# A change to a kernel

A Trainium2 kernel in raw Bass. Each change is traced through the code before it is run; then its result is given, and at the end why.

## The inputs

From the reference program:

~~~python
D_MODEL = 2048
BATCH = 1
SEQ = 256
DEPTH = 2
MIX_WIDTH = D_MODEL
A_HEAD_DIM = 64
A_WIDTH = 3 * D_MODEL // 8
A_Q_HEADS = A_WIDTH // A_HEAD_DIM
A_KV_HEADS = A_Q_HEADS // 3
A_GROUP = A_Q_HEADS // A_KV_HEADS
A_KV_WIDTH = A_KV_HEADS * A_HEAD_DIM
WINDOW = 128
ATTN_BLOCK = 128
ROPE_THETA = 500000.0
ROT_DIM = A_HEAD_DIM // 4
B_WIDTH = D_MODEL // 4
B_CONV_WIDTH = 31
C_HEAD_DIM = 128
C_HEADS = (MIX_WIDTH - A_WIDTH - B_WIDTH) // C_HEAD_DIM
C_WIDTH = C_HEADS * C_HEAD_DIM
C_CONV_WIDTH = 4
CHUNK = 64
EPS = 1e-6
MAX_POS_OFFSET = 4096
COL_SPLITS = (A_WIDTH, A_KV_WIDTH, A_KV_WIDTH, A_WIDTH,
              2 * B_WIDTH, B_WIDTH,
              3 * C_WIDTH, C_HEADS, C_HEADS, C_WIDTH)
IN_COLS = sum(COL_SPLITS)
EXPAND = 2
D_INNER = EXPAND * D_MODEL
PLE_DIM = 256
N_MIXERS = 2
POOL_WINDOWS = (2, 4, 8, 16)
N_POOL_GROUPS = len(POOL_WINDOWS)
POOL_GROUP_DIM = D_INNER // N_POOL_GROUPS
LRU_HEADS = 16
LRU_BLOCK = D_INNER // LRU_HEADS
CONV_WIDTH = 4
def setup_inputs(seed=0):
    out = dict(first_inputs(seed))
    for name, value in second_inputs(seed + 1).items():
        if name != "x":
            out[name + "_2"] = value
    return out
def setup_inputs(seed=0):
    import zlib
    import numpy as np
    out = dict(_drawn_inputs(seed))
    spreads = {}
    factors = {'norm_w': 2.894,
     'q_norm_w': 8.0,
     'k_norm_w': 8.0,
     'sinks': 18.051,
     'b_conv_b': 5.075,
     'b_ln_w': 8.0,
     'b_ln_b': 8.0,
     'b_pw_b': 6.482,
     'c_onorm_w': 5.056,
     'conv_b_2': 26.952,
     'lru_ba_2': 194.001,
     'lru_bx_2': 64.0,
     'g_ple_in_2': 32.84,
     'g_pre_2': 6.934,
     'g_post_2': 8.0,
     'pool_b_2': 8.0,
     'pool_scale_2': 8.0,
     'lru_wa_2': 4.732,
     'g_ple_out_2': 8.0}
    for name, (base, spread) in spreads.items():
        noise = np.random.default_rng([zlib.crc32(name.encode()), seed]).standard_normal(out[name].shape)
        drawn = base * np.exp(spread * noise) if base else spread * noise
        out[name] = __import__('jax').numpy.asarray(drawn.astype(out[name].dtype))
    for name, factor in factors.items():
        out[name] = (out[name] * factor).astype(out[name].dtype)
    return out
~~~

## The kernel

This version passes the check below. Parts that the changes do not touch are left out, as marked.

~~~python
import numpy as np
import concourse.bass as bass
from concourse import mybir
from contextlib import ExitStack
F32 = mybir.dt.float32
F32R = mybir.dt.float32r
I32 = mybir.dt.int32
ALU = mybir.AluOpType
ACT = mybir.ActivationFunctionType
AX = mybir.AxisListType
T = 256
NRAW = 5
# ... lines 13 to 100 left out
def const_columns():
    i = np.arange(128)
    c = {}
    c["ident"] = np.eye(128)
# ... lines 105 to 107 left out
    up = lambda m: ((i[:, None] // m) == (i[None, :] // m)) & ((i[:, None] % m) < m // 2) & ((i[None, :] % m) >= m // 2)
# ... lines 109 to 115 left out
    c["ones"] = np.ones((128, 128))
    c["eps"] = np.full((128, 1), 1e-6)
    c["zero"] = np.zeros((128, 1))
    inv = np.float32(500000.0) ** (-np.arange(0, 16, 2, dtype=np.float32) / np.float32(16))
    c["invf"] = np.broadcast_to(inv, (128, 8))
    for g, w in enumerate((2, 4, 8, 16)):
# ... lines 122 to 124 left out
CHAN = ["norm_w", "b_conv_w", "b_conv_b", "b_ln_w", "b_ln_b", "b_pw_b", "c_conv_w", "c_onorm_w", "g_pre_2",
        "pool_b_2", "pool_scale_2", "conv_w_2", "conv_b_2", "lru_ba_2", "lru_bx_2", "lru_L_2", "g_ple_in_2"]
ROW = ["q_norm_w", "k_norm_w", "sinks", "c_a_log", "c_dt_bias"]
SHAPE = {"norm_w": (2, 2048), "b_conv_w": (2, 31, 512), "b_conv_b": (2, 512), "b_ln_w": (2, 512), "b_ln_b": (2, 512),
         "b_pw_b": (2, 512), "c_conv_w": (2, 4, 2304), "c_onorm_w": (2, 128), "g_pre_2": (2, 2048),
         "pool_b_2": (1, 4096), "pool_scale_2": (1, 4096), "conv_w_2": (1, 4, 4096), "conv_b_2": (1, 4096),
# ... lines 131 to 137 stand in the diff
    const = const_columns()
    for name in table_order():
        at[name] = n
        n += const[name].shape[1] if name in const else int(np.prod(SHAPE[name])) // (128 if name in CHAN else 1)
# ... lines 142 to 149 left out
    def up(self, name, *key, by=1):
        self.count[name] = self.count.get(name, 0) + by
        if not self.final:
            assert not key or (name, key) not in self.at, (name, key)
            self.at[name, key] = self.count[name]
        return self.sem[name], by
    def to(self, name, *key):
        return self.sem[name], self.at[name, key] if self.final else 1
# ... lines 158 to 168 left out
    def wait_ge(self, sem, value):
        if self.seen.get(id(sem), 0) < value:
            self.seen[id(sem)] = value
            self.e.wait_ge(sem, value)
def rest(n):
    for _ in range(n):
        yield
def sides_of():
# ... lines 177 to 186 left out
    def begin(g, first=False):
        active.insert(0 if first else len(active), g)
        return g
    return begin, pump, finish
def program(nc, wall, tab, pos_d, pT_d, xin, xT_d, gpost_d, gplo_d, xsave, out):
    chunks = plan()
    NCH = len(chunks)
    AT, NT = column_table()
    split_at = [c for c in range(NCH) if chunks[c][0] in SPLIT]
    split_no = {c: s for s, c in enumerate(split_at)}
# ... lines 197 to 202 stand in the diff
        W = ctx.enter_context(nc.sbuf_tensor("W", [128, NRAW, SLOT], F32))
        WL = nc.alloc_sbuf_tensor_at("WL", [128, NRAW, SLOT], F32R, offset=nc.sbuf_base - 4 * NRAW * SLOT)
        WH = ctx.enter_context(nc.sbuf_tensor("WH", [128, NSPL, SLOT], F32R))
# ... lines 206 to 210 left out
        q_at = nc.sbuf_base - 4 * NQ
        def over(name, off, shape, dt=F32):
            return nc.alloc_sbuf_tensor_at(name, shape, dt, offset=q_at + 4 * off)
        X = over("X", 10240, [128, 2, 2048])
        Y = over("Y", 0, [128, 16, 256])
        X0 = over("X0", 0, [128, 16, 256])
        SQ0 = over("SQ0", 4096, [128, 16, 256])
        O = over("O", 0, [128, 2, 2048])
        YS = over("YS", 4096, [128, 8, 2, 256], F32R)
        YH, YL = (YS[:, :, k, :] for k in range(2))
        YC = over("YC", 4096, [128, 4, 2, 256], F32R)
        D = over("D", 14336, [128, 8, 2, 256], F32R)
        DH, DL = (D[:, :, k, :] for k in range(2))
        E = over("E", 14336, [128, 2, 2048])
        PS = ctx.enter_context(nc.psum_tensor("PS", [128, 4096], F32))
        K = Signals(nc, ctx)
        up, to = K.up, K.to
        def tb(name, off=0, n=1):
            return TB[:, AT[name] + off:AT[name] + off + n]
        def tbl(name, n=128):
            return TB[:, AT[name]:AT[name] + n]
        def row(name, l):
            w = SHAPE[name][1]
            return TB[:, AT[name] + l * w:AT[name] + (l + 1) * w]
        def sc(off, n):
            assert off + n <= NQ - 4096, (off, n)
            return Q[:, 4096 + off:4096 + off + n]
# ... lines 238 to 251 left out
        def sums(g, b, k):
            v = PS[:, 2048 * (g % 2) + 1024 * b:2048 * (g % 2) + 1024 * b + 1024]
            return v.rearrange("p (i k t) -> p i k t", i=2, k=2)[:, :, k, :]
        def sbank(*key):
# ... lines 256 to 262 stand in the diff
        gs = SM[:, 128:512]
        sm = SM[:, 512:640]
# ... lines 265 to 278 stand in the diff
        SQX = sc(5120, 512)
        ACC = QA[:, 2560:3584].rearrange("p (m c) -> p m c", m=4)
        GP, GL, JUNK = Q[:, 8192:10240], Q[:, 18432:20480], Q[:, 20480:20992]
        JUNK2 = Q[:, 20992:21504]
        PT = Q[:, 21760:22272].rearrange("p (k t) -> p k t", k=2)
        PTL = over("PTL", 21760, [128, 2, 256], F32R)
        PTH = nc.alloc_sbuf_tensor_at("PTH", [128, 2, 256], F32R, offset=q_at - 4 * 512)
        ZT = Q[:, 8192:10240].rearrange("p (i c) -> p i c", i=8)
        PU, PA, PB = (Q[:, 18432 + 1088 * k:19520 + 1088 * k].rearrange("p (i c) -> p i c", i=4) for k in range(3))
        RAWL = Q[:, 14336:15372].rearrange("p (i c) -> p i c", i=4)
        UCS = (Q[:, 15372:16396], Q[:, 20512:21536])
# ... lines 290 to 295 stand in the diff
        ng = SM[:, 672:704]
        LEVELS = (4, 8, 16, 32, 64, 128)
        def rb(n):
            return RBT[:, :].unsqueeze(1).to_broadcast([128, n, 256])
# ... lines 300 to 308 left out
        for c, ch in enumerate(chunks):
            count[ch[0], ch[1]] = c
        za_end = {}
        for c, (name, l, k0, nk, c0, n) in enumerate(chunks):
# ... lines 313 to 315 left out
        lru_end = max(c for c, ch in enumerate(chunks) if ch[0] == "w_in_2" and ch[1] == 1)
        pool_end = max(c for c, ch in enumerate(chunks) if ch[0] == "w_in_2" and ch[1] == 0)
# ... lines 318 to 321 left out
        for c, (name, l, k0, nk, c0, n) in enumerate(chunks):
# ... lines 323 to 329 left out
        def sync(e, w):
            K_slot = [0]
            off = 0
            for c, (name, l, k0, nk, c0, n) in enumerate(chunks):
                if c == NP + 4:
                    e.dma_start(TB[:, NM:], tab[:, NM:]).then_inc(*up("tab", by=16))
                if c == NP:
                    e.dma_start(TB[:, NH:NM], tab[:, NH:NM]).then_inc(*up("near", by=16))
# ... lines 338 to 344 left out
                if c == 0:
                    e.dma_start(TB[:, 0:NH], tab[:, 0:NH]).then_inc(*up("head", by=16))
# ... lines 347 to 354 left out
        def tensor(e, w):
# ... lines 356 to 358 left out
            def mm(o, l, r, start=True, stop=True):
                return e.matmul(o, l, r, start=start, stop=stop, skip_group_check=True)
# ... lines 361 to 380 left out
            class Group:
# ... lines 382 to 386 left out
                def feed(self, kts=None, col=0, half=None, hi_first=False):
                    c = here["c"]
                    name, l, k0, nk, c0, n = chunks[c]
                    if c in split_no:
                        s = split_no[c] % NSPL
                        hi, lo = (v[:, i, 0:nk * n].rearrange("p (k n) -> p k n", k=nk)
# ... lines 393 to 401 left out
                    for kl, kt in enumerate(kts):
# ... lines 403 to 415 left out
                        for n_p, (wt, s) in enumerate(passes):
# ... lines 417 to 419 left out
                            first = self.done == 0 and n_p == 0
# ... lines 421 to 444 left out
                def halves(self, l):
                    c = here["c"]
                    name, _, k0, nk, c0, n = chunks[c]
                    hi, lo = (v[:, i, 0:nk * n].rearrange("p (k n) -> p k n", k=nk)
                              for v, i in ((WH, split_no[c] % NSPL), (WL, c % NRAW)))
                    w.wait_ge(*to("lo", c))
                    for j in range(2):
                        for kl in range(nk):
                            x = self.src(k0 + kl)
                            for n_p, (wt, s) in enumerate(((lo, x[:, 0]), (hi, x[:, 1]), (hi, x[:, 0]))):
                                i = mm(self.bank[j][:, 0:n], s[:, 128 * j:128 * j + 128], wt[:, kl], start=False,
# ... lines 456 to 470 left out
            def turn(n, i, *ready):
# ... lines 472 to 475 left out
                for t in range(2):
                    if n >= 3 and i == 0:
                        w.wait_ge(*(to(*ready) if t else to("x_v", "first", ready[1], ready[2])))
                    for k, b in zip((4 * i, 4 * i + 2), both):
                        for j in range(2):
                            c = 128 * (k + j)
                            o = e.transpose(b[:, 256 * j + 128 * t:256 * j + 128 * t + 128], X[:, t, c:c + 128], ident)
                        if t:
                            o.then_inc(*up("norm_p", n, k))
            def first_opening():
# ... lines 486 to 491 left out
                w.wait_ge(*to("norm_v", 0, "sq"))
                for k in range(2):
                    o = mm(b[:, 0:256], ones, SQ0[:, k, :], start=(k == 0), stop=(k == 1))
                o.then_inc(*up("norm_p", 0, "rb"))
                g.all()
            def factors():
# ... lines 498 to 500 left out
                for t in range(2):
                    o = e.transpose(b[:, 128 * t:128 * t + 128], RBT[:, 128 * t:128 * t + 128], ident)
                o.then_inc(*up("norm_p", 0, "sm"))
            def opening(n, *steps, mode="cm"):
                def factors():
# ... lines 506 to 508 left out
                    mm(b[:, 0:256], ones, SM[:, 704:960]).then_inc(*up("norm_p", n, "rb"))
# ... lines 510 to 517 left out
            def decays(l):
# ... lines 519 to 521 left out
                mm(b[:, 0:12], tbl("cum"), gs[:, 12:24])
                mm(b[:, 16:28], ones, gs[:, 12:24], start=False).then_inc(*up("dn_p", l, "gc"))
                for k in range(3):
                    b = side(("dn", l, "eg", k), ("dn_v", l, "di", k), ("dn_a", l, "eg", k))
                    for j in range(4):
                        u = 4 * k + j
                        i = mm(b[:, 128 * j:128 * j + 128], gs[:, 12 + u:13 + u].to_broadcast([128, 128]),
                               tbl("cum"), start=(j == 0))
# ... lines 530 to 540 stand in the diff
                    for j in range(4):
                        u = 4 * k + j
                        i = mm(b[:, 128 * j:128 * j + 128], gs[:, u:u + 1].to_broadcast([128, 128]), ident,
                               start=(j == 0))
                    i.then_inc(*up("dn_p", l, "bt", k))
                yield from rest(8)
                for k in range(3):
                    for which, rhs_ in (("kk", KB), ("kq", CQ)):
                        b = side(("dn", l, which, k), ("dn_v", l, which, k))
                        w.wait_ge(*to("dn_v", l, "kb", 2))
                        for j in range(4):
                            us = slice(128 * (4 * k + j), 128 * (4 * k + j) + 128)
                            i = mm(b[:, 128 * j:128 * j + 128], CK[:, us], rhs_[:, us], start=(j == 0))
# ... lines 554 to 556 left out
                lo, hi = slice(0, 64), slice(64, 128)
                def blocks(k):
                    for u in range(6 * k, 6 * k + 6):
                        for r, rows in enumerate((lo, hi)):
# ... lines 561 to 563 left out
                def by_head(r, u):
                    c = 384 * r + 64 * (u // 2)
                    return (lo, hi)[u % 2], slice(c, c + 64)
                for k in range(2):
                    b = side(("dn", l, "tu", k), ("dn_a", l, "tu", k))
                    w.wait_ge(*to("dn_v", l, "uu", 1 + k))
                    for rows, at, near, wide, first in blocks(k):
                        i = mm(b[rows, at], UU[rows, wide], ident[rows, rows], start=first)
# ... lines 572 to 575 left out
                for src, which in ((CV, "tv"), (CK, "tk")):
                    for k in range(3):
                        b = side(("dn", l, which, k), ("dn_v", l, which, k))
                        for j in range(4):
                            us = slice(128 * (4 * k + j), 128 * (4 * k + j) + 128)
                            i = e.transpose(b[:, 128 * j:128 * j + 128], src[:, us], ident)
                        i.then_inc(*up("dn_p", l, which, k))
                    yield from rest(2)
                def upper_of_lower(m):
                    for k in range(2):
                        b = side(("dn", l, "tr", m, k), ("dn_a", l, "u", m, k))
                        if m == 64:
                            for rows, at, near, wide, first in blocks(k):
                                i = mm(b[rows, at], TC[rows, near], ident[rows, rows], start=first)
                        else:
                            rows = (lo, hi)[k]
                            for q in range(6):
                                i = e.transpose(b[:, 64 * q:64 * q + 64], TC[rows, 128 * q:128 * q + 128],
                                                ident[rows, rows])
                        i.then_inc(*up("dn_p", l, "tr", m, k))
                for m in LEVELS[:-1]:
# ... lines 597 to 602 left out
                    if m == 4:
                        for k in range(2):
                            for rows, at, near, wide, first in blocks(k):
                                i = mm(bs[k][rows, at], DS[rows, wide], TC[rows, near], start=first)
                            i.then_inc(*up("dn_p", l, "x", m, k))
                    else:
                        for q in range(6):
                            for k, rows in enumerate((lo, hi)):
                                for u in (2 * q, 2 * q + 1):
                                    wide = slice(128 * u + 64 * k, 128 * u + 64 * k + 64)
                                    i = mm(bs[k][(lo, hi)[u % 2], 64 * q:64 * q + 64], DS[rows, wide],
# ... lines 614 to 623 left out
                    for u in range(12):
                        for r, rows in enumerate((lo, hi)):
                            if m == 4:
                                i = mm(bs[u // 6][rows, 64 * (u % 6):64 * (u % 6) + 64],
# ... lines 628 to 631 left out
                            else:
                                held, there = by_head(r, u)
                                i = mm(bs[u % 2][rows, 64 * (u // 2):64 * (u // 2) + 64], UC[held, there],
# ... lines 635 to 639 left out
                for k in range(2):
                    b = side(("dn", l, "x", 128, k), ("dn_v", l, "x", 128, k))
                    for u in range(6 * k, 6 * k + 6):
                        i = mm(b[hi, 64 * (u % 6):64 * (u % 6) + 64], DS[lo, 128 * u + 64:128 * u + 128],
# ... lines 644 to 647 left out
                for k in range(2):
# ... lines 649 to 651 left out
                    for u in range(6 * k, 6 * k + 6):
                        i = mm(b[lo, 64 * (u % 6):64 * (u % 6) + 64], XC[hi, 64 * u:64 * u + 64],
                               UU[hi, 128 * u + 64:128 * u + 128], start=(u % 6 == 0))
# ... lines 655 to 657 left out
                for k in range(3):
                    b = side(("dn", l, "uv", k), ("dn_a", l, "uv", k))
                    for j in range(4):
                        us = slice(128 * (4 * k + j), 128 * (4 * k + j) + 128)
                        i = mm(b[:, 128 * j:128 * j + 128], UU[:, us], RV[:, us], start=(j == 0))
                    i.then_inc(*up("dn_p", l, "uv", k))
                for k in range(2):
                    b = side(("dn", l, "wk", k), ("dn_a", l, "wk", k))
                    for h in range(3 * k, 3 * k + 3):
                        us = slice(256 * h + 128, 256 * h + 256)
                        i = mm(b[:, 128 * (h % 3):128 * (h % 3) + 128], RW[:, us], UU[:, us], start=(h % 3 == 0))
# ... lines 669 to 673 left out
                for k in range(2):
                    b = side(("dn", l, "kv", k), ("dn_a", l, "s", k))
                    for h in range(3 * k, 3 * k + 3):
                        i = mm(b[:, 128 * (h % 3):128 * (h % 3) + 128], KD[:, of(0, h)], U2[:, of(0, h)],
                               start=(h % 3 == 0))
                    i.then_inc(*up("dn_p", l, "kv", k))
                for k in range(2):
                    b = side(("dn", l, "o", 0, k), ("dn_a", l, "o", 0, k))
                    for h in range(3 * k, 3 * k + 3):
                        i = mm(b[:, 128 * (h % 3):128 * (h % 3) + 128], U2[:, of(0, h)], DI[:, of(0, h)],
# ... lines 684 to 687 left out
                for k in range(2):
                    b = side(("dn", l, "ws", k), ("dn_v", l, "vn", k))
                    for h in range(3 * k, 3 * k + 3):
                        i = mm(b[:, 128 * (h % 3):128 * (h % 3) + 128], WT[:, of(1, h)], SS[:, 128 * h:128 * h + 128],
# ... lines 692 to 695 left out
                for k in range(2):
                    b = side(("dn", l, "o", 1, k), ("dn_a", l, "o", 1, k))
                    for h in range(3 * k, 3 * k + 3):
                        o = b[:, 128 * (h % 3):128 * (h % 3) + 128]
                        hs = slice(128 * h, 128 * h + 128)
# ... lines 701 to 711 stand in the diff
                w.wait_ge(*to("cf_v", l, "taps"))
                for m in range(4):
                    i = mm(b[:, 0:256], ones, ACC[:, m, :], start=(m == 0), stop=(m == 3))
# ... lines 715 to 717 left out
                w.wait_ge(*to("cf_a", l, "sq"))
                for m in range(4):
                    i = mm(b[:, 0:256], ones, CFT[:, 256 * m:256 * m + 256], start=(m == 0), stop=(m == 3))
                i.then_inc(*up("cf_p", l, "var"))
                yield
            def attention(l):
# ... lines 724 to 729 left out
                for k in range(5):
                    b = side(("at", l, "qt", k), ("at_a", l, "qt", k))
                    for j in range(2):
                        n = 2 * k + j
                        for t in range(2):
                            src = q4[:, t, 2 * n:2 * n + 2, :].rearrange("p a d -> p (a d)") if n < 6 else \
                                kr[:, t, n - 6, :, :].rearrange("p r d -> p (r d)")
                            i = e.transpose(b[:, 256 * j + 128 * t:256 * j + 128 * t + 128], src, ident)
                    i.then_inc(*up("at_p", l, "qt", k))
                yield from rest(3)
                def scores(q):
                    w.wait_ge(*to("at_a", l, "qt", 4))
                    for h in range(4 * q, 4 * q + 4):
                        b = side(("at", l, "s", h), ("at_v", l, "s", h))
                        b0 = 64 * (h % 2)
                        mm(b[:, 0:128], qt[b0:b0 + 64, h // 2, 0:128], kt2[b0:b0 + 64, h // 3, 0:128])
                        mm(b[:, 128:384], qt[b0:b0 + 64, h // 2, 128:256], kt2[b0:b0 + 64, h // 3, 0:256],
                           start=False).then_inc(*up("at_p", l, "s", h))
                def turned(q):
                    w.wait_ge(*to("at_v", l, "p", q))
                    for n in range(3 * q, 3 * q + 3):
                        b = side(("at", l, "turn", n), ("at_a" if n % 2 else "at_v", l, "turn", n))
                        for j in range(4):
                            u = 4 * n + j
                            i = e.transpose(b[:, 128 * j:128 * j + 128], AP_[:, 128 * u:128 * u + 128], ident)
# ... lines 755 to 771 left out
                for n in range(3):
                    b = side(("at", l, "av", n), ("at_v", l, "av", n))
                    for j in range(2):
                        for q in range(2):
# ... lines 776 to 778 left out
                            mm(o[:, 0:128], av[:, 0, vs], s3[:, h, 0:128], start=(j == 0))
                            mm(o[:, 128:256], av[:, 0, vs], s3[:, h, 128:256], start=False, stop=False)
                            i = mm(o[:, 128:256], av[:, 1, vs], s3[:, h, 256:384], start=False)
                    i.then_inc(*up("at_p", l, "av", n))
                yield
            def block1(l):
# ... lines 785 to 794 left out
                dc = begin(decays(l), first=True)
# ... lines 796 to 926 left out
        def scalar(e, w):
# ... lines 928 to 930 left out
            def act(o, a, f, *sig, lag=0, **k):
                if len(past) > lag:
                    w.wait_ge(*past[-1 - lag])
                sig = sig or ("step_a",)
                e.activation(o, a, f, **k).then_inc(*up(*sig))
                past.append((K.sem[sig[0]], K.count[sig[0]]))
            def lnexp():
                e.preload_act_table_set(LNEXP)
            def high(c):
# ... lines 940 to 945 left out
                e.activation(WH[:, s % NSPL, 0:m], W[:, c % NRAW, 0:m], ACT.Copy).then_inc(*up("hi", c))
# ... lines 947 to 967 left out
            def rstd(sid, o):
                w.wait_ge(*to("norm_v", "sum", sid))
                act(o, SM[:, 8:10], ACT.Ln, scale=1.0 / 2048, bias=tb("eps"))
                act(o, o, ACT.Exp, "norm_a", "rstd", sid, scale=-0.5, bias=0.0)
            def first_sums(dst, g, *ready):
                for r in ready:
                    w.wait_ge(*to(*r))
                for b in range(2):
                    act(dst(b), sums(g, b, 0), ACT.Copy, *(("ev_a", g) if b else ()), lag=b)
# ... lines 977 to 981 left out
            gain = {0: AT["norm_w"], 1: AT["norm_w"] + 16, 2: AT["g_pre_2"], 3: AT["g_ple_in_2"],
                    4: AT["g_pre_2"] + 16, 5: AT["g_ple_in_2"] + 16}
            def turned(n, k, dst, *name):
                w.wait_ge(*to("norm_p", n, k))
                for j in range(2):
                    act(dst[:, k + j, :], sbank("norm", n, k)[:, 256 * j:256 * j + 256], ACT.Copy,
# ... lines 988 to 993 left out
            def entry(n):
                def upper_of(k, after):
                    w.wait_ge(*to("chunk", free_h[n, after]))
                    act(HH[:, k:k + 2, :], XT[:, k:k + 2, :], ACT.Copy, "norm_a", n, "hh", k + 1)
# ... lines 998 to 1026 left out
            def taps(l, i, n, g):
# ... lines 1028 to 1031 left out
                for m in range(4 * i, 4 * i + n):
                    wk = AT["c_conv_w"] + 72 * l + 54 + m
                    act(CT[:, m, :], RAW[:, m, 3:259], ACT.Copy,
# ... lines 1035 to 1038 left out
            def decays(l, g4):
                w.wait_ge(*to("ev_v", g4))
                act(gs[:, 84:96], gs[:, 120:132], ACT.Tanh, "dn_a", l, "th", scale=0.5, bias=0.0)
                act(gs[:, 24:30], row("c_a_log", l), ACT.Exp, "dn_a", l, "ea", scale=1.0, bias=0.0)
# ... lines 1043 to 1050 left out
                for k in range(3):
                    cs = slice(512 * k, 512 * k + 512)
                    w.wait_ge(*to("dn_v", l, "di", k))
                    act(heads(EG)[:, 2 * k:2 * k + 2, 1, :], quad(sbank("dn", l, "eg", k))[:, 1::2, :], ACT.Exp,
                        "dn_a", l, "eg", k, scale=1.0, bias=0.0, lag=2 if k else 0)
# ... lines 1056 to 1062 stand in the diff
                for k in range(6):
                    w.wait_ge(*to("dn_p", l, "ss", k))
                    act(rn[:, 512 * k:512 * k + 512], sbank("dn", l, "ss", k), ACT.Ln, "dn_a", l, "ln", k,
                        scale=1.0, bias=tb("eps"), lag=min(k, 3))
                act(rn, rn, ACT.Exp, "dn_a", l, "rn", scale=-0.5, bias=0.0)
                yield from rest(11 + 7 + 4)
                for k in range(2):
                    w.wait_ge(*to("dn_p", l, "tu", k))
                    act(TC[:, 384 * k:384 * k + 384], sbank("dn", l, "tu", k)[:, 0:384], ACT.Copy, "dn_a", l, "tu", k,
# ... lines 1072 to 1074 left out
                for m in LEVELS:
                    yield
                    if 4 < m < 128:
                        for k in range(2):
                            w.wait_ge(*to("dn_p", l, "tr", m // 2, k))
                            act(UC[:, 384 * k:384 * k + 384], sbank("dn", l, "tr", m // 2, k)[:, 0:384], ACT.Copy,
                                "dn_a", l, "u", m // 2, k, lag=k)
                    if m == 128:
                        for k in range(2):
                            w.wait_ge(*to("dn_p", l, "tr", 64, k))
                            for r in range(2):
                                act(corner(UU, r, r)[:, 6 * k:6 * k + 6, :],
                                    six(sbank("dn", l, "tr", 64, k)[64 * r:64 * r + 64, :]), ACT.Copy,
# ... lines 1088 to 1090 left out
                for k in range(3):
                    w.wait_ge(*to("dn_p", l, "uv", k))
                    act(U2[:, 512 * k:512 * k + 512], sbank("dn", l, "uv", k), ACT.Copy, "dn_a", l, "uv", k,
                        lag=k)
                for k in range(2):
                    w.wait_ge(*to("dn_p", l, "wk", k))
                    act(heads(WT)[:, 3 * k:3 * k + 3, 1, :], three(sbank("dn", l, "wk", k)), ACT.Copy,
                        "dn_a", l, "wk", k, lag=2 + k)
                yield from rest(2)
                def out_of(t):
                    for k in range(2):
                        w.wait_ge(*to("dn_p", l, "o", t, k))
                        act(heads(OC)[:, 3 * k:3 * k + 3, t, :], three(sbank("dn", l, "o", t, k)), ACT.Copy,
                            "dn_a", l, "o", t, k, lag=k)
                for k in range(2):
                    w.wait_ge(*to("dn_p", l, "kv", k))
                    act(SS[:, 384 * k:384 * k + 384], sbank("dn", l, "kv", k)[:, 0:384], ACT.Copy, "dn_a", l, "s", k,
                        lag=k)
                yield
# ... lines 1110 to 1117 stand in the diff
                    act(KD[:, 512 * k:512 * k + 512], sbank("dn", l, "on", k), ACT.Ln, "dn_a", l, "on", k,
                        scale=1.0 / 128, bias=tb("eps"), lag=k)
                act(KD, KD, ACT.Exp, "dn_a", l, "onr", scale=-0.5, bias=0.0)
            def conformer(l, g):
# ... lines 1122 to 1126 left out
                for m in range(4):
                    wk = TB[:, AT["b_conv_w"] + 124 * l + 120 + m:AT["b_conv_w"] + 124 * l + 121 + m]
                    act(ACC[:, m, :], HB[:, m, 30:286], ACT.Identity, *(("cf_a", l, "acc") if m == 3 else ()),
                        scale=wk, bias=tb("b_conv_b", 4 * l + m), lag=m)
                yield from rest(153)
                w.wait_ge(*to("cf_v", l, "mu"))
                act(CFT, ACC.rearrange("p m c -> p (m c)"), ACT.Square, "cf_a", l, "sq")
                yield from rest(4)
                rs = CFT[:, 0:256]
                lnexp()
                w.wait_ge(*to("cf_p", l, "var"))
                act(rs, sbank("cf", l, "var")[:, 0:256], ACT.Ln, "cf_a", l, "ln", scale=1.0 / 512, bias=tb("eps"))
# ... lines 1139 to 1144 left out
            def attention(l):
# ... lines 1146 to 1148 left out
                act(SQ, QK, ACT.Square, "at_a", l, "sq")
                yield
                lnexp()
                w.wait_ge(*to("at_v", l, "ss"))
                act(sm[:, 0:32], sm[:, 0:32], ACT.Ln, scale=1.0 / 64, bias=tb("eps"))
                act(sm[:, 0:32], sm[:, 0:32], ACT.Exp, "at_a", l, "rs", scale=-0.5, bias=0.0)
                yield from rest(17)
                for k in range(5):
                    dst = QT[:, 512 * k:512 * k + 512] if k < 3 else KT2[:, 512 * (k - 3):512 * (k - 3) + 512]
                    w.wait_ge(*to("at_p", l, "qt", k))
                    act(dst, sbank("at", l, "qt", k), ACT.Copy, "at_a", l, "qt", k, lag=min(k, 3))
                yield from rest(3)
                yield from rest(4)
                def scores(q):
                    hs = slice(4 * q, 4 * q + 4)
                    w.wait_ge(*to("at_v", l, "mx", q))
                    for h in range(4 * q, 4 * q + 4):
                        for b_, (c0, c1) in enumerate(((0, 128), (128, 384))):
# ... lines 1167 to 1170 left out
                def turned(q):
                    for n in range(3 * q, 3 * q + 3):
                        if n % 2:
                            w.wait_ge(*to("at_p", l, "turn", n))
                            act(AS[:, 512 * n:512 * n + 512], sbank("at", l, "turn", n), ACT.Copy,
# ... lines 1176 to 1195 left out
            def block1(l):
# ... lines 1197 to 1203 left out
                else:
                    for i in range(NP):
# ... lines 1206 to 1210 left out
                        if i == 0:
                            w.wait_ge(*to("head"))
# ... lines 1213 to 1526 left out
        def vector(e, w):
# ... lines 1528 to 1538 left out
            def tt(o, a, b, op, *sig, lag=0):
                before(lag)
                e.tensor_tensor(o, a, b, op).then_inc(*after(sig))
# ... lines 1542 to 1550 left out
            def copy(o, a, *sig, lag=0):
                before(lag)
                e.tensor_copy(o, a).then_inc(*after(sig))
# ... lines 1554 to 1562 left out
            def low(c):
# ... lines 1564 to 1566 left out
                w.wait_ge(*to("hi", c))
                e.tensor_tensor(WL[:, c % NRAW, 0:m], W[:, c % NRAW, 0:m], WH[:, s % NSPL, 0:m].bitcast(F32),
                                ALU.subtract).then_inc(*up("lo", c))
# ... lines 1570 to 1590 left out
            def total(sid):
                w.wait_ge(*to("norm_a", "ss", sid, *((2, 1) if sid in (5, 9) else (3, 1))))
# ... lines 1593 to 1608 left out
            def add_squares(k, n, i):
                w.wait_ge(*to("norm_a", 0, "sq", i))
# ... lines 1611 to 1645 left out
            def opening(n, sid):
# ... lines 1647 to 1660 left out
                copy(RBT[:, :], sbank("norm", n, "rb")[:, 0:256], "norm_v", n, "rb")
# ... lines 1662 to 1674 left out
            def rope_tables():
# ... lines 1676 to 1678 left out
                copy(posf, POSI[:, 0:2])
                for t in range(2):
                    ts(ang[:, 8 * t:8 * t + 8], tbl("invf", 8), posf[:, t:t + 1], None, ALU.mult, None)
# ... lines 1682 to 1709 left out
            def taps(l, i, n):
                wo = AT["c_conv_w"] + 72 * l
# ... lines 1712 to 1721 left out
            def decays(l):
# ... lines 1723 to 1726 left out
                tt(a3, a3, row("c_dt_bias", l).unsqueeze(2).to_broadcast([128, 6, 2]), ALU.add, "dn_v", l, "adt")
# ... lines 1728 to 1733 left out
                copy(pair(gs[:, 36:60]), pair(sbank("dn", l, "gc")[:, 0:32])[:, :, 0:12], "dn_v", l, "gc")
                tt(kdw, gls, gcs, ALU.subtract, "dn_v", l, "kdw")
                for k in range(3):
                    w.wait_ge(*to("dn_p", l, "eg", k))
                    for j in range(4):
                        u = 4 * k + j
                        ts(DI[:, 128 * u:128 * u + 128], sbank("dn", l, "eg", k)[:, 128 * j:128 * j + 128],
                           gcs[:, u:u + 1], 0.0, ALU.subtract, ALU.min, *(("dn_v", l, "di", k) if j == 3 else ()),
                           lag=min(u, 3))
# ... lines 1743 to 1749 stand in the diff
                tt(CK, CK, rn[:, 1536:3072], ALU.mult, lag=1)
                yield from rest(5)
                w.wait_ge(*to("dn_a", l, "di", 2))
                u12 = lambda v: v.rearrange("p (u c) -> p u c", u=12)
                tt(u12(DS), u12(DI), tbl("strict").unsqueeze(1).to_broadcast([128, 12, 128]), ALU.mult)
                yield
                tt(u12(DI), u12(DI), tbl("incl").unsqueeze(1).to_broadcast([128, 12, 128]), ALU.mult)
# ... lines 1757 to 1762 left out
                for k in range(3):
# ... lines 1764 to 1767 left out
                    tt(DI[:, cs], sbank("dn", l, "kq", k), DI[:, cs], ALU.mult, "dn_v", l, "kq", k, lag=1)
                    tt(quad(UU[:, cs]), quad(DS[:, cs]), tbl("lv2").unsqueeze(1).to_broadcast([128, 4, 128]), ALU.mult,
                       lag=1)
                    tt(quad(UU[:, cs]), quad(UU[:, cs]), ident.unsqueeze(1).to_broadcast([128, 4, 128]), ALU.add,
# ... lines 1772 to 1792 left out
                for m in LEVELS[:-1]:
                    for k in range(2):
                        w.wait_ge(*to("dn_p", l, "x", m, k))
                        tt(six(XC[:, 384 * k:384 * k + 384]), six(sbank("dn", l, "x", m, k)),
                           tbl(f"lv{m}", 64).unsqueeze(1).to_broadcast([128, 6, 64]), ALU.mult, "dn_v", l, "x", m, k,
# ... lines 1798 to 1807 left out
                for k in range(2):
                    w.wait_ge(*to("dn_p", l, "x", 128, k))
                    copy(XC[64:128, 384 * k:384 * k + 384], sbank("dn", l, "x", 128, k)[64:128, 0:384],
                         "dn_v", l, "x", 128, k, lag=k)
                yield from rest(2)
                for k in range(2):
                    w.wait_ge(*to("dn_p", l, "u", 128, k))
                    copy(corner(UU, 0, 1)[:, 6 * k:6 * k + 6, :], six(sbank("dn", l, "u", 128, k)[0:64, :]),
                         "dn_v", l, "u", 128, k, lag=k)
                yield from rest(2)
                yield from rest(6)
                w.wait_ge(*to("dn_a", l, "uv", 2))
                for k in range(2):
# ... lines 1821 to 1827 stand in the diff
                w.wait_ge(*to("dn_a", l, "zc", 1))
                tt(yc, yc, OC, ALU.mult, "dn_v", l, "y")
            def conformer(l):
                wo = AT["b_conv_w"] + 124 * l
# ... lines 1832 to 1835 left out
                tt(HB[:, :, 30:286], HB[:, :, 30:286], yb, ALU.mult, "cf_v", l, "hb")
                yield from rest(4)
                w.wait_ge(*to("cf_a", l, "acc"))
                for k in range(30):
                    for m in range(4):
                        wk = TB[:, wo + 4 * k + m:wo + 4 * k + m + 1]
                        end = ("cf_v", l, "taps") if k == 29 and m == 3 else ()
                        stt(ACC[:, m, :], HB[:, m, k:k + 256], wk, ACC[:, m, :], ALU.mult, ALU.add, *end,
# ... lines 1844 to 1853 left out
                tt(ACC, ACC, CFT[:, 0:256].unsqueeze(1).to_broadcast([128, 4, 256]), ALU.mult, "cf_v", l, "nrm")
                yield
            def attention(l):
                qk3 = QK.rearrange("p (n d) -> p n d", d=64)
                w.wait_ge(*to("at_a", l, "sq"))
                reduce(sm[:, 0:32], SQ.rearrange("p (n d) -> p n d", d=64), ALU.add, "at_v", l, "ss")
# ... lines 1860 to 1879 left out
                tt(x1, r4[0], r4[1], ALU.subtract)
                tt(x2, r4[2], r4[3], ALU.add, lag=1)
                kr = KR.rearrange("p (t n r d) -> p t n r d", t=2, n=4, r=2)
                for t in range(2):
                    copy(kr[:, t], q4[:, t, 12:16, :].unsqueeze(2).to_broadcast([128, 4, 2, 64]),
# ... lines 1885 to 1890 left out
                def scores(q):
                    hs = slice(4 * q, 4 * q + 4)
                    for h in range(4 * q, 4 * q + 4):
                        w.wait_ge(*to("at_p", l, "s", h))
                        stt(s3[:, h, :], sbank("at", l, "s", h)[:, 0:384], 0.125, tbl("amask", 384), ALU.mult, ALU.add,
                            "at_v", l, "s", h, lag=h % 4)
                    for b_, (c0, c1) in enumerate(parts):
# ... lines 1898 to 1901 left out
                    tt(es[:, :, hs], sk, m2[:, :, hs], ALU.subtract, "at_v", l, "mx", q, lag=1)
                def weights(q):
# ... lines 1904 to 1907 left out
                    for b_, (c0, c1) in enumerate(parts):
# ... lines 1909 to 1911 left out
                def turned(q):
                    for n in range(3 * q, 3 * q + 3):
                        if n % 2 == 0:
                            w.wait_ge(*to("at_p", l, "turn", n))
                            copy(AS[:, 512 * n:512 * n + 512], sbank("at", l, "turn", n), "at_v", l, "turn", n,
# ... lines 1917 to 1940 left out
                        ysplit(l, 2 * n - 2, 1)
                yield
            def ysplit(l, k, lag):
                w.wait_ge(*to("y_a", l, k))
# ... lines 1945 to 1950 stand in the diff
                if not l:
                    rope_tables()
                g = group(4)
                scaled(lambda b: Y[:, 6 + 2 * b:8 + 2 * b, :], g)
                if not l:
                    w.wait_ge(*to("norm_p", 0, "sm"))
                    copy(SM[:, 10:12], sbank("norm", 0, "sm")[:, 0:256:128], "norm_v", 0, "sm")
# ... lines 1958 to 1965 left out
                dc = begin(decays(l), first=True)
                for i in range(5):
# ... lines 1968 to 1970 left out
                    if i == 2:
                        finish(dc)
                        dn = begin(delta_net(l), first=True)
# ... lines 1974 to 1982 left out
                for k in (10, 12):
                    w.wait_ge(*to("y_a", l, k))
                    tt(YC[:, k - 10:k - 8, 1, :], Y[:, k:k + 2, :], YC[:, k - 10:k - 8, 0, :].bitcast(F32), ALU.subtract,
# ... lines 1986 to 2011 left out
            def lower_pt(l):
                w.wait_ge(*to("u_a", "pT", l))
                tt(PTL[:, :, :], PT, PTH[:, :, :].bitcast(F32), ALU.subtract, "d_v", "pT", l)
            def out_part(l, g, halves=1):
                for hf in range(halves):
                    if halves == 2 and hf:
                        finish(here["last"])
                    for i in range(4):
# ... lines 2020 to 2032 left out
                        if final:
                            w.wait_ge(*to("norm_a", "ss", 3 + 4 * l, i, 1))
# ... lines 2035 to 2103 left out
            def lru_layer():
# ... lines 2105 to 2116 left out
                def chain(n, gi):
# ... lines 2118 to 2126 left out
                    for k, c_ in enumerate(cut):
                        w.wait_ge(*to("step_a", "sq", n, k))
# ... lines 2129 to 2184 left out
            def post(l, n):
# ... lines 2186 to 2216 left out
                def gained(i, t):
                    v = E[:, t, 512 * i:512 * i + 512]
                    if i < 3:
                        w.wait_ge(*to("norm_a", "ss", 5 + 4 * l, i, t))
# ... lines 2221 to 2315 left out
~~~

## The check

Each version is built for the chip and then run in the instruction-level simulator with its race detector on. The run must end, and the outputs must be finite and agree with the reference within bounds. A version can fail by a data race, a semaphore race, a deadlock, NaN or inf, wrong values, a read of memory that it has not written, or a refusal by the build. The simulator fills memory that was never written with NaN and refuses most reads of bytes that still belong to an earlier tile.

## Change 1, to the kernel above

~~~diff
--- before.py
+++ after.py
@@ -131,7 +131,7 @@
          "lru_ba_2": (1, 4096), "lru_bx_2": (1, 4096), "lru_L_2": (1, 4096), "g_ple_in_2": (2, 2048),
          "q_norm_w": (2, 64), "k_norm_w": (2, 64), "sinks": (2, 12), "c_a_log": (2, 6), "c_dt_bias": (2, 6)}
 def table_order():
-    first = ["eps", "norm_w", "ones", "ident", "invf", "b_conv_w", "b_conv_b", "c_conv_w", "c_a_log", "c_dt_bias"]
+    first = ["ones", "norm_w", "eps", "ident", "invf", "b_conv_w", "b_conv_b", "c_conv_w", "c_a_log", "c_dt_bias"]
     return first + [n for n in list(const_columns()) + CHAN + ROW if n not in first]
 def column_table():
     at, n = {}, 0
@@ -197,6 +197,7 @@
     ctx = ExitStack()
     with ctx:
         TB = ctx.enter_context(nc.sbuf_tensor("TB", [128, NT], F32))
+        tab_at = nc.sbuf_base - 4 * NT
         SM = ctx.enter_context(nc.sbuf_tensor("SM", [128, 1056], F32))
         POSI = ctx.enter_context(nc.sbuf_tensor("POSI", [128, 8], I32))
         RBT = ctx.enter_context(nc.sbuf_tensor("RBT", [128, 256], F32))
@@ -256,7 +257,7 @@
             i = K.bank.get(key, 0)
             return PS[:, 2048 + 512 * i:2560 + 512 * i]
         ident, ones = tbl("ident"), tbl("ones")
-        NH, NM = AT["ones"] + 128, AT["c_dt_bias"] + 12
+        NH, NM = AT["eps"] + 1, AT["c_dt_bias"] + 12
         DIAG = pair(SM[:, 704:960])
         ROPE = SM[:, 64:96]
         sin_t, cos_t = (ROPE[:, 16 * k:16 * k + 16].rearrange("p (t c) -> p t c", t=2) for k in range(2))
@@ -265,14 +266,14 @@
         RAW = sc(0, 18 * 259).rearrange("p (i c) -> p i c", i=18)
         CT = sc(4662, 4608).rearrange("p (i c) -> p i c", i=18)
         CQ, CK, CV = sc(4662, 1536), sc(4662 + 1536, 1536), sc(4662 + 3072, 1536)
-        o0 = 4662 + 4608
+        o0 = 4664 + 4608
         KB, EG, DS, DI, KD = (sc(o0 + 1536 * k, 1536) for k in range(5))
         SS, VN = CK[:, 0:768], KB[:, 0:768]
         UU, TT_, XX = sc(0, 1536), sc(1536, 1536), sc(3072, 1536)
         TC, UC, XC = TT_[:, 0:768], TT_[:, 768:1536], XX[:, 0:768]
         RV, RW, U2, WT, OC = KB, CV, TT_, XX, DS
-        HB = sc(16950, 1144).rearrange("p (m c) -> p m c", m=4)
-        CFT = sc(16950, 1024)
+        HB = sc(16952, 1144).rearrange("p (m c) -> p m c", m=4)
+        CFT = sc(16952, 1024)
         QK, AV, KR, QT, KT2 = QA[:, 0:2048], QA[:, 2048:2560], sc(2048, 1024), sc(3584, 1536), sc(5120, 1024)
         AP_, AS, SQ = sc(6144, 4608), sc(10752, 4608), sc(5120, 2048)
         XT = sc(2048, 3072).rearrange("p (k c) -> p k c", k=12)
@@ -290,6 +291,11 @@
         ucs = [v.rearrange("p (i c) -> p i c", i=4) for v in UCS]
         LRU = (tuple(Q[:, 16396 + 1024 * k:17420 + 1024 * k] for k in range(3)),
                tuple(QA[:, 1024 * k:1024 * k + 1024] for k in range(3)))
+        ONER = nc.alloc_sbuf_tensor_at("ONER", [128, 128], F32R, offset=tab_at + 4 * AT["ones"])
+        SQL = over("SQL", 4096, [128, 3072], F32R)
+        KBR = over("KBR", 4096 + o0, [128, 1536], F32R)
+        DIR = over("DIR", 4096 + o0 + 3 * 1536, [128, 1536], F32R)
+        KDR = over("KDR", 4096 + o0 + 4 * 1536, [128, 1536], F32R)
         MIX = QA[:, 0:1024].rearrange("p (j t) -> p j t", j=4)
         SQ2 = Q[:, 19468:20492]
         c8 = SM[:, 640:672]
@@ -530,11 +536,11 @@
                     i.then_inc(*up("dn_p", l, "eg", k))
             def delta_net(l):
                 yield from rest(21 + 8)
-                sq = sc(0, 3072)
-                w.wait_ge(*to("dn_a", l, "sq"))
+                w.wait_ge(*to("dn_v", l, "sql"))
                 for k in range(6):
                     b = side(("dn", l, "ss", k), ("dn_a", l, "ln", k))
-                    mm(b, ones, sq[:, 512 * k:512 * k + 512]).then_inc(*up("dn_p", l, "ss", k))
+                    mm(b, ONER[:, :], (KBR, KDR)[k // 3][:, 512 * (k % 3):512 * (k % 3) + 512], stop=False)
+                    mm(b, ONER[:, :], SQL[:, 512 * k:512 * k + 512], start=False).then_inc(*up("dn_p", l, "ss", k))
                 yield from rest(11)
                 for k in range(3):
                     b = side(("dn", l, "bt", k), ("dn_v", l, "kb", k))
@@ -701,11 +707,12 @@
                         mm(o, SS[:, hs], CQ[:, of(1, h)], start=(h % 3 == 0), stop=False)
                         i = mm(o, VN[:, hs], DI[:, of(1, h)], start=False)
                     i.then_inc(*up("dn_p", l, "o", 1, k))
-                yield from rest(4)
-                w.wait_ge(*to("dn_a", l, "oo"))
+                yield from rest(5)
+                w.wait_ge(*to("dn_v", l, "ool"))
                 for k in range(3):
                     b = side(("dn", l, "on", k), ("dn_a", l, "on", k))
-                    mm(b, ones, DI[:, 512 * k:512 * k + 512]).then_inc(*up("dn_p", l, "on", k))
+                    mm(b, ONER[:, :], KBR[:, 512 * k:512 * k + 512], stop=False)
+                    mm(b, ONER[:, :], DIR[:, 512 * k:512 * k + 512], start=False).then_inc(*up("dn_p", l, "on", k))
             def conformer(l):
                 yield from rest(157)
                 b = side(("cf", l, "mu"), ("cf_v", l, "mu"))
@@ -1056,7 +1063,9 @@
                     act(DI[:, cs], DI[:, cs], ACT.Exp, "dn_a", l, "di", k, scale=1.0, bias=0.0, lag=1)
             def delta_net(l):
                 yield from rest(21)
-                act(sc(0, 3072), sc(4662, 3072), ACT.Square, "dn_a", l, "sq")
+                act(sc(0, 3072), sc(4662, 3072), ACT.Square)
+                act(KBR[:, :], sc(0, 1536), ACT.Copy, "dn_a", l, "sqh", 0)
+                act(KDR[:, :], sc(1536, 1536), ACT.Copy, "dn_a", l, "sqh", 1, lag=1)
                 yield from rest(8)
                 lnexp()
                 rn = sc(0, 3072)
@@ -1110,8 +1119,9 @@
                 out_of(0)
                 yield from rest(6)
                 out_of(1)
-                act(DI, OC, ACT.Square, "dn_a", l, "oo")
-                yield from rest(4)
+                act(DI, OC, ACT.Square)
+                act(KBR[:, :], DI, ACT.Copy, "dn_a", l, "oo")
+                yield from rest(5)
                 lnexp()
                 for k in range(3):
                     w.wait_ge(*to("dn_p", l, "on", k))
@@ -1743,7 +1753,12 @@
                 w.wait_ge(*to("dn_a", l, "bw"))
                 tt(gs[:, 60:72], gs[:, 60:72], bt, ALU.mult)
             def delta_net(l):
-                yield from rest(21 + 8)
+                yield from rest(21 + 3)
+                for k, hi in enumerate((KBR, KDR)):
+                    w.wait_ge(*to("dn_a", l, "sqh", k))
+                    tt(SQL[:, 1536 * k:1536 * k + 1536], sc(1536 * k, 1536), hi[:, :].bitcast(F32), ALU.subtract,
+                       *(("dn_v", l, "sql") if k else ()), lag=k)
+                yield from rest(5)
                 rn = sc(0, 3072)
                 w.wait_ge(*to("dn_a", l, "rn"))
                 stt(CQ, CQ, float(128 ** -0.5), rn[:, 0:1536], ALU.mult, ALU.mult)
@@ -1821,7 +1836,10 @@
                     w.wait_ge(*to("dn_p", l, "ws", k))
                     tt(three(VN[:, 384 * k:384 * k + 384]), heads(U2)[:, 3 * k:3 * k + 3, 1, :],
                        three(sbank("dn", l, "ws", k)), ALU.subtract, "dn_v", l, "vn", k, lag=k)
-                yield from rest(9)
+                yield from rest(5)
+                w.wait_ge(*to("dn_a", l, "oo"))
+                tt(DIR[:, :], DI, KBR[:, :].bitcast(F32), ALU.subtract, "dn_v", l, "ool")
+                yield from rest(5)
                 w.wait_ge(*to("dn_a", l, "onr"))
                 stt(OC, OC, TB[:, AT["c_onorm_w"] + l:AT["c_onorm_w"] + l + 1], KD, ALU.mult, ALU.mult)
                 yc = Y[:, 10:16, :].rearrange("p i c -> p (i c)")
@@ -1945,6 +1963,9 @@
                 tt(HL[:, k:k + 2, :], Y[:, k:k + 2, :], HH[:, k:k + 2, :].bitcast(F32), ALU.subtract, "y_v", l, k,
                    lag=lag)
             def block1(l):
+                if not l:
+                    w.wait_ge(*to("head"))
+                    copy(ONER[:, :], ones)
                 zero(HB[:, :, 0:30])
                 g = opening(l, l) if l else first_opening()
                 scaled(lambda b: HB[:, 2 * b:2 * b + 2, 30:286], g)
~~~

### Trace

1. Inventory, in diff order.
- `table_order`: "ones" and "eps" swap places in the TB column order.
- `tab_at`: byte address of TB.
- `NH` becomes `AT["eps"] + 1`.
- `o0` goes to 4664+4608; HB and CFT go to 16952.
- New F32R views: ONER over the ones columns, SQL over sc(0,3072), and KBR, DIR, KDR over KB, DI, KD.
- Tensor "ss" and "on": one fp32 matmul becomes two F32R matmuls in one bank.
- Scalar: squares are followed by rounded copies into KBR and KDR ("sqh"); near the end, DI is copied into KBR ("oo").
- Vector: residuals into SQL ("sql") and DIR ("ool"), with rest counts changed.
- Vector block1: waits for "head", then copies ones onto ONER.

2. Table. Old columns: eps 0, norm_w 1..32, ones 33..160, NH 161. New columns: ones 0..127, norm_w 128..159 (4096/128 = 32 columns), eps 160, NH 161. The head DMA still covers 0..160, and "near" still starts at 161 with ident. NM is unchanged. Every printed access goes through `AT`, so the names move together.

3. ONER address. `tab_at = nc.sbuf_base - 4 * NT` directly after TB gives TB's start if the allocation occupies exactly 4*NT bytes. `q_at` and WL are formed in the same way, but NT is not a visibly round number. Some const columns are left out, so NT and any rounding cannot be computed. This stays a residual risk. With exact sizes, ONER is TB columns 0..127.

4. Scratch layout. KB 9272..10807, EG 10808..12343, DS 12344..13879, DI 13880..15415, KD 15416..16951, HB 16952..18095. CT ends at 4662+4608 = 9270, below KB. KD ends exactly where HB starts. Is there room? `sc` asserts off+n <= NQ-4096. PT reaches Q column 22272, so NQ-4096 is at least 18176, and 18096 fits. The views use offsets 4096+9272, +3*1536 and +4*1536, which match the indices of KB, DI and KD in the tuple.

5. Writing ones in place. Does the tensor engine read `ones` while vector writes it? The vector line is `w.wait_ge(*to("head"))` followed by `copy(ONER[:, :], ones)`, before `first_opening()`. The printed first use on tensor follows `w.wait_ge(*to("norm_v", 0, "sq"))`, a vector signal given later. VectorE is strict FIFO by the Trainium skill's TensorE page, and the following `zero` comes with its own ordering helper. Scalar's early table reads are norm_w and eps, which are other columns. The later table DMAs write from column 161 up. "head" is raised at c == 0 by sync and needs nothing from vector, so the added wait makes no cycle. The value 1.0 survives F32R rounding.

6. First split, scalar. Square writes sc(0,3072). KBR copy has lag 0 and so waits for Square. KDR copy has `lag=1`, giving `past[-2]`, which is again Square. Sources are sc(0,1536) and sc(1536,1536), and each destination is 1536 wide. The first Ln (k=0) has lag 0 and waits for the KDR copy.

7. Are KB and KD free at this point? Their printed delta writes come later: KB by the "kb" products after "bt", KD after the "tk" transposes. `finish(dc)` precedes `begin(delta_net(l))` on vector. Decays use EG and DI, neither of which is touched by these copies. Other users of the bytes (X, GL, JUNK) belong to other phases. X's second half also lies under CT up to 9270, so X must be dead before the taps fill CT. The remaining waits are in left-out lines, and nothing printed contradicts them.

8. First split, vector. k=0: waits for sqh 0, SQL[0:1536] = squares - KBR, in place at equal element positions. k=1: waits for sqh 1, handles 1536..3071 and raises "sql" with lag 1. Does "sql" cover k=0? The two instructions touch disjoint bytes, and FIFO execution on VectorE puts k=0 ahead; the DI loop signals only at j == 3 with lag up to 3 in the same manner. Scalar's KDR copy still reads sc(1536..) while k=0 writes sc(0..1535), which is disjoint. Its KBR copy has completed by sqh 0.

9. "ss" matmuls. k=0: KBR[0:512] and SQL[0:512]. k=2: KBR[1024:1536] and SQL[1024:1536]. k=3: `(KBR, KDR)[1]` at 0 with SQL[1536:2048]. k=5: KDR[1024:1536] and SQL[2560:3072]. Output is 512 fp32, exactly one bank. The first has start set and the second start=False, so it adds. `mm` defaults leave start=True on the first and stop=True on the last. Both operands are F32R, each written by an instruction with F32R output. High plus residual keeps near fp32 precision, as in the weight split.

10. Overwrites after "ss". Ln k writes rn[512k..] only after "ss" k, which read that very slice of SQL. Later matmuls read later slices. Vector's kb writes come after it has waited for "rn", which follows all six "ss". KBR and KDR are thus consumed first.

11. Step counts. Vector had rest(29) before "rn"; now 24 + 5 = 29. Scalar produces sqh at 21, vector consumes at 24, tensor waits for sql at 29. Producers stay ahead of consumers in generator steps, so no cycle appears. Removed "dn_a sq" had its printed reader on tensor, which is replaced.

12. Second split. `out_of(1)` waits for both "o",1 results, so all reads of DI and of VN (KB 0:768) by tensor are complete, and RV's reader "uv" is older. Square writes DI, and the KBR copy at lag 0 signals "oo". Vector waits for oo and writes DIR = DI - KBR; the copy that read DI is the one that signalled. Tensor waits for "ool" and sums KBR and DIR per 512 columns, start then add. KD is written by Ln into separate bytes.

13. Could attention overwrite KBR before "on"? AP_ spans sc 6144..10751 and overlaps KB 9272..10751. It also overlaps CK, which holds SS until "o",1, so attention cannot freely overlap this delta. The exact `finish` is left out. Tensor issues matmuls in program order, and the score writes wait for tensor's "at_p s". An overlap would need attention to begin inside the last few rests, which no printed line shows.

14. Step counts at the end. Vector had 9, now 5 + 5 = 10. Scalar had 4, now 5. Tensor had 4, now 5. Scalar's oo falls at or before vector's +5 position if the old 9 and 4 matched, so the schedule keeps its alignment.

15. Weighing. No certain fault was found. Residual risks are the `tab_at` arithmetic and unseen users of KB and KD. The riskiest new access is tensor's read of KBR, KDR and SQL, closed by `w.wait_ge(*to("dn_v", l, "sql"))`, which itself follows both sqh waits. The forecast is that the version passes.

Verdict before the run: it passes the check (chance of passing: 80 in 100).

### Result

The version read memory that it had not written, or went out of bounds.

~~~text
RuntimeError: Attempt to read data for sbuf tensor TB (id: 6) accessed memory that's potentially conflicting with
  - ONER_61 (line 294, 
~~~

## Trying a fix

The printed message names TB as the tensor read and ONER, allocated at line 294, as the conflicting owner; it is cut before the reading line and addresses. `ONER` lies over TB's ones columns. `copy(ONER[:, :], ones)` reads them through TB and writes them through ONER. Later fp32 matmuls, likely first the one on `SQ0[:, k, :]` in `first_opening`, still take `ones` from `tbl("ones")`, so they read ONER's bytes under the old name. The ONER allocation plus that copy set this off. Every reader after the copy must use ONER; only the copy's source stays in TB. Rebinding `ones` once covers the opening, the decays, both conformer sums and other uses of that name. Separate storage would need 512 more bytes per partition, and the free space is not printed.

~~~diff
--- before.py
+++ after.py
@@ -293,4 +293,5 @@
                tuple(QA[:, 1024 * k:1024 * k + 1024] for k in range(3)))
         ONER = nc.alloc_sbuf_tensor_at("ONER", [128, 128], F32R, offset=tab_at + 4 * AT["ones"])
+        ones = ONER[:, :].bitcast(F32)
         SQL = over("SQL", 4096, [128, 3072], F32R)
         KBR = over("KBR", 4096 + o0, [128, 1536], F32R)
@@ -1966,5 +1967,5 @@
                 if not l:
                     w.wait_ge(*to("head"))
-                    copy(ONER[:, :], ones)
+                    copy(ONER[:, :], tbl("ones"))
                 zero(HB[:, :, 0:30])
                 g = opening(l, l) if l else first_opening()
~~~

The copy reads TB's DMA data once; afterwards fp32 and F32R matmuls both read what ONER wrote, with value 1.0 unchanged. No storage, signal or count changes. Remaining risks are a left-out reader spelled `tbl("ones")`, a use of `ones` before the copy, padding that makes `tab_at` wrong, or a later fault in the split squares. The same bitcast already serves `WH` and `KBR`. A pass is more likely than not. Chance of passing: 73 in 100.

The patched version passed the check.

The pass confirms that reading the ones through ONER satisfies the check; it does not show which reader was refused, and the patched version was not run on a chip. The patch only quiets the check: the instructions, bytes and order stay the same, and no part of the change or overlap is lost. The copy still reads TB in the patched version, so its own read was not the refused one.

## Why change 1 failed

The check's own rule decides the case: it refuses most reads of bytes that still belong to another tensor, whatever they hold. Before the change only the head DMA wrote these columns, under TB, the name that every use of `ones` read. The code suggests the checker alone objects, since the copy puts 1.0 over 1.0 and either name reads the same bytes. A chip was not run.

The trace in hindsight. Step 5 went wrong. It asked only about order and value, and so took ordered reads of unchanged bytes as acceptable under either name. The line `ident, ones = tbl("ident"), tbl("ones")` was printed, so asking which name last wrote the columns, and which name each later matmul reads, would have exposed the fault.

Step 3 put the risk in the arithmetic of `tab_at`; the patched version keeps that offset and passes, so it was not the fault. Step 15 ranked the reads of KBR, KDR and SQL as the riskiest new access and did not weigh the reads of `ones` under the old name, so its forecast was wrong.

To carry over. When a change rewrites part of a buffer through an aliased tensor, list every later read of those bytes and check that it uses the name that last wrote them, even where the values do not change.
